# A change to a kernel

A Trainium2 kernel in Tile for eight cores. Each change is traced through the code before it is run; then its result is given, and at the end why.

## The reference

~~~python
import math
import jax, jax.numpy as jnp
from jax import lax
import numpy as np
D_MODEL = 1024
BATCH = 1
SEQ = 512
DEPTH = 1
CHUNK = 64
Q_BLOCK = 128
FOX_HEADS = 8
FOX_HEAD_DIM = 64
FOX_WIDTH = FOX_HEADS * FOX_HEAD_DIM
DIFF_HEADS = 4
DIFF_HALF_DIM = 64
DIFF_HEAD_DIM = 2 * DIFF_HALF_DIM
DIFF_WIDTH = DIFF_HEADS * DIFF_HEAD_DIM
MIX_WIDTH = FOX_WIDTH + DIFF_WIDTH
IN_COLS = 3 * FOX_WIDTH + FOX_HEADS + 3 * DIFF_WIDTH
PEER_HEADS = 8
PEER_N_KEYS = 128
PEER_N_EXPERTS = PEER_N_KEYS * PEER_N_KEYS
PEER_HALF_DIM = 128
PEER_QUERY_DIM = 2 * PEER_HALF_DIM
PEER_TOPK = 16
PEER_TOKEN_BLOCK = 128
RMS_EPS = 1e-6
kernel_name = "hybrid_fox_diffattn_peer_block"
def _rmsnorm(x, g):
    xf = x.astype(jnp.float32)
    y = xf * lax.rsqrt(jnp.mean(xf * xf, axis=-1, keepdims=True) + RMS_EPS)
    return (y * g.astype(jnp.float32)).astype(x.dtype)
def _alibi_slopes(n):
    return jnp.asarray([2.0 ** (-8.0 * (i + 1) / n) for i in range(n)], dtype=jnp.float32)
def _sweep(body, n_blocks):
    out = lax.map(body, jnp.arange(n_blocks))
    nb, b, h, qb, dv = out.shape
    return out.transpose(1, 0, 3, 2, 4).reshape(b, nb * qb, h * dv)
def _forgetting_attention(q, k, v, log_f):
    seq = q.shape[2]
    scale = FOX_HEAD_DIM ** -0.5
    c = jnp.cumsum(log_f, axis=-1)
    key_pos = jnp.arange(seq)
    def body(i):
        start = i * Q_BLOCK
        qb = lax.dynamic_slice_in_dim(q, start, Q_BLOCK, axis=2)
        cq = lax.dynamic_slice_in_dim(c, start, Q_BLOCK, axis=2)
        t = start + jnp.arange(Q_BLOCK)
        logits = (jnp.einsum('bhqd,bhkd->bhqk', qb, k).astype(jnp.float32) * scale
                  + (cq[..., :, None] - c[..., None, :]))
        mask = key_pos[None, :] <= t[:, None]
        p = jax.nn.softmax(jnp.where(mask, logits, -jnp.inf), axis=-1)
        return jnp.einsum('bhqk,bhkd->bhqd', p.astype(v.dtype), v)
    return _sweep(body, seq // Q_BLOCK)
def _differential_attention(q1, k1, q2, k2, v, lam, lambda_init, subln_g):
    seq = q1.shape[2]
    scale = DIFF_HALF_DIM ** -0.5
    slopes = _alibi_slopes(DIFF_HEADS)
    key_pos = jnp.arange(seq)
    def body(i):
        start = i * Q_BLOCK
        q1b = lax.dynamic_slice_in_dim(q1, start, Q_BLOCK, axis=2)
        q2b = lax.dynamic_slice_in_dim(q2, start, Q_BLOCK, axis=2)
        t = start + jnp.arange(Q_BLOCK)
        dist = jnp.abs(t[:, None] - key_pos[None, :]).astype(jnp.float32)
        alibi = -slopes[:, None, None] * dist[None]
        mask = (key_pos[None, :] // CHUNK) <= (t[:, None] // CHUNK)
        l1 = jnp.einsum('bhqd,bhkd->bhqk', q1b, k1).astype(jnp.float32) * scale + alibi
        l2 = jnp.einsum('bhqd,bhkd->bhqk', q2b, k2).astype(jnp.float32) * scale + alibi
        a1 = jax.nn.softmax(jnp.where(mask, l1, -jnp.inf), axis=-1)
        a2 = jax.nn.softmax(jnp.where(mask, l2, -jnp.inf), axis=-1)
        attn = a1 - lam * a2
        o = jnp.einsum('bhqk,bhkd->bhqd', attn.astype(v.dtype), v)
        return _rmsnorm(o, subln_g) * (1.0 - lambda_init)
    return _sweep(body, seq // Q_BLOCK)
def _peer(xn, w_q, sub_keys, u_tab, v_tab):
    b, s, d = xn.shape
    blocks = xn.reshape(-1, PEER_TOKEN_BLOCK, d)
    def body(xb):
        q = (xb @ w_q).reshape(PEER_TOKEN_BLOCK, PEER_HEADS, 2, PEER_HALF_DIM)
        sc = jnp.einsum('thpd,hpkd->thpk', q, sub_keys).astype(jnp.float32)
        s1, i1 = lax.top_k(sc[:, :, 0], PEER_TOPK)
        s2, i2 = lax.top_k(sc[:, :, 1], PEER_TOPK)
        cand = (s1[..., :, None] + s2[..., None, :]).reshape(PEER_TOKEN_BLOCK, PEER_HEADS, -1)
        cidx = (i1[..., :, None] * PEER_N_KEYS + i2[..., None, :]).reshape(PEER_TOKEN_BLOCK, PEER_HEADS, -1)
        top_s, pos = lax.top_k(cand, PEER_TOPK)
        eidx = jnp.take_along_axis(cidx, pos, axis=-1)
        g = jax.nn.softmax(top_s, axis=-1).astype(xb.dtype)
        u_sel = jnp.take(u_tab, eidx, axis=0)
        hid = jax.nn.gelu(jnp.einsum('thkd,td->thk', u_sel, xb), approximate=False) * g
        v_sel = jnp.take(v_tab, eidx, axis=0)
        return jnp.einsum('thk,thkd->td', hid, v_sel)
    return lax.map(body, blocks).reshape(b, s, d)
def setup_float32(seed: int = 0) -> dict:
    key = jax.random.key(0)
    ks = jax.random.split(key, 17)
    f32 = jnp.float32
    n = lambda k, shape, sc: jax.random.normal(k, shape, f32) * sc
    return {
        "x": n(ks[0], (BATCH, SEQ, D_MODEL), 1.0),
        "norm1_g": 1.0 + n(ks[1], (DEPTH, D_MODEL), 0.02),
        "w_in": n(ks[2], (DEPTH, D_MODEL, IN_COLS), D_MODEL ** -0.5),
        "b_f": 2.5 + n(ks[3], (DEPTH, FOX_HEADS), 0.5),
        "lambda_q1": n(ks[4], (DEPTH, DIFF_HALF_DIM), 0.1),
        "lambda_k1": n(ks[5], (DEPTH, DIFF_HALF_DIM), 0.1),
        "lambda_q2": n(ks[6], (DEPTH, DIFF_HALF_DIM), 0.1),
        "lambda_k2": n(ks[7], (DEPTH, DIFF_HALF_DIM), 0.1),
        "subln_g": 1.0 + n(ks[8], (DEPTH, DIFF_HEAD_DIM), 0.02),
        "w_out": n(ks[9], (DEPTH, MIX_WIDTH, D_MODEL), MIX_WIDTH ** -0.5),
        "norm2_g": 1.0 + n(ks[10], (DEPTH, D_MODEL), 0.02),
        "peer_w_q": n(ks[11], (DEPTH, D_MODEL, PEER_HEADS * PEER_QUERY_DIM), D_MODEL ** -0.5),
        "peer_sub_keys": n(ks[12], (DEPTH, PEER_HEADS, 2, PEER_N_KEYS, PEER_HALF_DIM), PEER_HALF_DIM ** -0.5),
        "peer_u": n(ks[13], (DEPTH, PEER_N_EXPERTS, D_MODEL), D_MODEL ** -0.5),
        "peer_v": n(ks[14], (DEPTH, PEER_N_EXPERTS, D_MODEL), 0.5),
        "final_g": 1.0 + n(ks[15], (D_MODEL,), 0.02),
    }
def reference_float32(x, norm1_g, w_in, b_f, lambda_q1, lambda_k1, lambda_q2, lambda_k2,
              subln_g, w_out, norm2_g, peer_w_q, peer_sub_keys, peer_u, peer_v, final_g):
    b, s, _ = x.shape
    split_pts = np.cumsum([FOX_WIDTH, FOX_WIDTH, FOX_WIDTH, FOX_HEADS, DIFF_WIDTH, DIFF_WIDTH])
    h = x
    for layer in range(DEPTH):
        xn = _rmsnorm(h, norm1_g[layer])
        proj = xn @ w_in[layer]
        qa, ka, va, fa, qb, kb, vb = jnp.split(proj, split_pts, axis=-1)
        heads_a = lambda t: t.reshape(b, s, FOX_HEADS, FOX_HEAD_DIM).transpose(0, 2, 1, 3)
        log_f = jax.nn.log_sigmoid((fa + b_f[layer]).astype(jnp.float32)).transpose(0, 2, 1)
        out_a = _forgetting_attention(heads_a(qa), heads_a(ka), heads_a(va), log_f)
        heads_b = lambda t: t.reshape(b, s, DIFF_HEADS, DIFF_HEAD_DIM).transpose(0, 2, 1, 3)
        qb_h, kb_h, vb_h = heads_b(qb), heads_b(kb), heads_b(vb)
        lambda_init = 0.8 - 0.6 * math.exp(-0.3 * layer)
        lam = (jnp.exp(jnp.sum(lambda_q1[layer].astype(jnp.float32) * lambda_k1[layer].astype(jnp.float32)))
               - jnp.exp(jnp.sum(lambda_q2[layer].astype(jnp.float32) * lambda_k2[layer].astype(jnp.float32)))
               + lambda_init)
        out_b = _differential_attention(
            qb_h[..., :DIFF_HALF_DIM], kb_h[..., :DIFF_HALF_DIM],
            qb_h[..., DIFF_HALF_DIM:], kb_h[..., DIFF_HALF_DIM:],
            vb_h, lam, lambda_init, subln_g[layer])
        mixed = jnp.concatenate([out_a, out_b], axis=-1)
        h = h + mixed @ w_out[layer]
        hn = _rmsnorm(h, norm2_g[layer])
        h = h + _peer(hn, peer_w_q[layer], peer_sub_keys[layer], peer_u[layer], peer_v[layer])
    return _rmsnorm(h, final_g)
_drawn_inputs = setup_float32
def setup_float32(seed=0):
    import zlib
    import numpy as np
    out = dict(_drawn_inputs(seed))
    spreads = {}
    factors = {}
    for name, (base, spread) in spreads.items():
        noise = np.random.default_rng([zlib.crc32(name.encode()), seed]).standard_normal(out[name].shape)
        drawn = base * np.exp(spread * noise) if base else spread * noise
        out[name] = __import__('jax').numpy.asarray(drawn.astype(out[name].dtype))
    for name, factor in factors.items():
        out[name] = (out[name] * factor).astype(out[name].dtype)
    return out
def setup_inputs():
    return {k: jnp.asarray(v).astype(jnp.bfloat16) for k, v in setup_float32(0).items()}
def reference(**inputs):
    out = reference_float32(**{k: v.astype(jnp.float32) for k, v in inputs.items()})
    return jax.tree.map(lambda v: v.astype(jnp.bfloat16), out)
~~~

## The kernel

This version passes the check below. Parts that the changes do not touch are left out, as marked.

~~~python
from concourse import mybir
import concourse.bass as bass
import ml_dtypes
import numpy as np
ALU = mybir.AluOpType
AF = mybir.ActivationFunctionType
BF = mybir.dt.bfloat16
F32 = mybir.dt.float32
U32 = mybir.dt.uint32
EPS = 1e-6
BIG = 3e38
NEG = -1e30
ALL = [list(range(8))]
RECTS = ((0, 1, 16), (1, 2, 8), (2, 4, 5), (4, 8, 3), (8, 16, 1))
NCAND = sum((b - a) * n for a, b, n in RECTS)
def input_shard_spec():
    s = ("core_a", "core_b", "hbm")
    return {
        "b_f": (None, s),
        "w_out": (None, None, s),
        "norm2_g": (None, s),
        "peer_w_q": (None, None, s),
        "peer_sub_keys": (None, s, None, None, None),
        "peer_u": (None, s, None),
        "peer_v": (None, s, None),
# ... lines 26 to 33 stand in the diff
    sel = np.zeros((128, 8, 128), np.float32)
    for k in range(8):
# ... lines 36 to 42 stand in the diff
        for tile, off, n in ((par, 0, 256), (3 - par, 256, 512)):
# ... lines 44 to 57 stand in the diff
def _kernel(tc, ins, outs):
    nc = tc.nc
    V, S, T, P = nc.vector, nc.scalar, nc.tensor, nc.gpsimd
    dram = {k: nc.inline_tensor(v, name="c_" + k) for k, v in _consts().items()}
    X = mybir.AxisListType.X
    def exchange(dst, src, pat, rearrange=False, **kw):
        with tc.collective(replica_groups=ALL, shared_outs=[dst], sems=1) as cc:
            kw["rearrange" if rearrange else "repeat"] = pat
            inc = cc.remote_dma_broadcast_einops(dst, src, remote_sem=cc.sems[0], **kw)
            cc.wait_inc(cc.sems[0], inc, acquire=[dst])
    AG = "R p f -> S p R f"
    with tc.sbuf_pool(name="sb", bufs=1) as sb, tc.psum_pool(name="ps", bufs=1) as ps:
        cnt = [0]
        def bank(tag="a", bufs=4, shape=(128, 512), dt=F32):
            cnt[0] += 1
            return ps.tile(list(shape), dt, name=f"ps{cnt[0]}", tag=tag, bufs=bufs)
        def f2(name, shape=(128, 512), dt=F32):
            cnt[0] += 1
            return sb.tile(list(shape), dt, name=f"{name}_{cnt[0]}", tag="f2", bufs=8)
        def big(name):
            return sb.tile([128, 8, 512], BF, name=name, tag="t8", bufs=4)
        def small(name, n, dt=F32, bufs=4):
# ... lines 80 to 89 stand in the diff
        rows = sb.tile([10, 128], BF, name="rows")
        S.dma_start(rows[0:8, :], ins["norm1_g"][0].rearrange("(k p) -> k p", p=128))
        P.dma_start(rows[8:9, :], ins["norm2_g"][0:1, :])
        P.dma_start(rows[9:10, :], ins["subln_g"][0:1, :])
        lamr = sb.tile([1, 4, 64], BF, name="lamr")
        for i, k in enumerate(("lambda_q1", "lambda_k1", "lambda_q2", "lambda_k2")):
            P.dma_start(lamr[:, i, :], ins[k][0:1, :])
        bfr = sb.tile([1, 1], BF, name="bfr")
        P.dma_start(bfr[:], ins["b_f"][0:1, :])
        fg8 = sb.tile([8, 128], BF, name="fg8")
        P.dma_start(fg8[:], ins["final_g"].rearrange("(k p) -> k p", p=128))
        W = sb.tile([128, 8, 577], BF, name="W", tag="w9", bufs=2)
        w = ins["w_in"][0]
        for o, src, n in ((0, pid * 64, 64), (64, pid * 64 + 512, 64), (384, pid * 64 + 1024, 64),
# ... lines 104 to 125 stand in the diff
        V.memset(onef[:], 1.0)
        epst = sb.tile([128, 1], F32, name="epst")
        V.memset(epst[:], EPS)
        pv = V.partition_id()
        iotj = sb.tile([128, 128, 16], BF, name="iotj")
        P.iota(iotj[:], [[1, 128], [0, 16]], base=0, channel_multiplier=0, allow_small_or_imprecise_dtypes=True)
        iotc = sb.tile([128, NCAND, 16], BF, name="iotc")
        P.iota(iotc[:], [[1, NCAND], [0, 16]], base=0, channel_multiplier=0, allow_small_or_imprecise_dtypes=True)
        pt = bank("s", 2)
# ... lines 135 to 142 stand in the diff
        for i in range(2):
            V.tensor_tensor(lj[:, i, :], lamr[:, 2 * i, :], lamr[:, 2 * i + 1, :], ALU.mult)
        V.tensor_reduce(l2[:], lj[:], X, ALU.add)
# ... lines 146 to 208 stand in the diff
            V.tensor_tensor_reduce(out=e[:, 0:n], in0=sp, in1=bias, scale=-0.125, scalar=BIG, op0=ALU.add, op1=ALU.min,
                                   accum_out=st[:, 0:1])
            S.activation(e[:, 0:n], e[:, 0:n], AF.Exp, scale=-1.0, bias=st[:, 0:1], accum_out=st[:, 1:2])
# ... lines 212 to 254 stand in the diff
            for kb in range(nb):
                T.transpose(tp[:, kb, :], pb[:, kb * 128:(kb + 1) * 128], ident)
            pd = sb.tile([128, 4, 128], BF, name=f"pd{s}", tag="pd", bufs=2)
# ... lines 258 to 276 stand in the diff
        ods = sb.tile([128, 256], BF, name="ods")
        S.activation(ods[:], od[:, 0:256], AF.Square)
        ssp = bank()
        T.matmul(ssp[:, 0:256], lhsT=ones[:], rhs=ods[:], start=True, stop=True)
        rsd = f2("rsd", (128, 256))
        rstd_of(rsd[:], ssp[:, 0:256], 1.0 / 128)
        ob = sb.tile([128, 256], BF, name="ob")
# ... lines 284 to 289 stand in the diff
        for r in range(8):
            for s in range(2):
                tile = r % 2 if s == 0 else 3 - r % 2
                T.matmul(hp[:, tile * 128:(tile + 1) * 128], lhsT=wod[:, r // 2, :], rhs=dg[:, r, s * 128:(s + 1) * 128],
                         start=False, stop=(r == 7), skip_group_check=True)
        hs = f2("hs")
        V.tensor_tensor(hs[:], hp[:], xT[:, bass.ds(pv, 1), :].rearrange("p a f -> p (a f)"), ALU.add)
        hg = sb.tile([128, 512], BF, name="hg")
        V.tensor_scalar(hg[:], hs[:], gcol[:, 8:9], None, ALU.mult)
        hsq = sb.tile([128, 512], BF, name="hsq")
        S.activation(hsq[:], hs[:], AF.Square)
        hgT = big("hgT")
        sp2 = bank("s", 2)
        T.matmul(sp2[0:1, :], lhsT=ones[:, 0:1], rhs=hsq[:], start=True, stop=True)
        ssr = f2("ssr", (1, 512))
        S.activation(ssr[:], sp2[0:1, :], AF.Copy)
# ... lines 306 to 316 stand in the diff
        for p in range(2):
            qp = bank()
            qps.append(qp)
            for k in range(8):
                T.matmul(qp[:], lhsT=wq[:, k, p * 128:(p + 1) * 128], rhs=hgT[:, k, :], start=(k == 0), stop=(k == 7))
            if p == 0:
                sp3 = bank("s", 2)
                T.matmul(sp3[:], lhsT=onef[0:8, :], rhs=ssg[:], start=True, stop=True)
                rb2 = f2("rb2")
                rstd_of(rb2[:], sp3[:], 1.0 / 1024)
                hn = sb.tile([128, 512], BF, name="hn")
                V.scalar_tensor_tensor(hn[:], hs[:], gcol[:, 8:9], rb2[:], ALU.mult, ALU.mult)
                hnT = big("hnT")
                exchange(hnT[:], hn[:], AG)
            S.activation(qhi[:, p, :], qp[:], AF.Copy)
            V.tensor_tensor(qlo[:, p, :], qp[:], qhi[:, p, :], ALU.subtract)
        rc2p = bank("g", 2)
        for tt in range(4):
            T.matmul(rc2p[:, tt:tt + 1], lhsT=rb2[0:1, tt * 128:(tt + 1) * 128], rhs=onef[0:1, 0:1], start=True, stop=True)
# ... lines 336 to 343 stand in the diff
            scs.append(sc)
            for h in range(2):
                sl = slice((pair * 2 + h) * 128, (pair * 2 + h + 1) * 128)
                for p in range(2):
                    T.matmul(sc[:, h, p, :], lhsT=qhi[:, p, sl], rhs=skT[:, p * 128:(p + 1) * 128], start=True, stop=False)
                    T.matmul(sc[:, h, p, :], lhsT=qlo[:, p, sl], rhs=skT[:, p * 128:(p + 1) * 128], start=False, stop=True)
        S.preload_act_table_set("gelu_and_others")
        st_ = [dict() for _ in range(4)]
        def route_a(qq):
            d = st_[qq]
            sc = scs[qq // 2][:, qq % 2]
            m = sb.tile([128, 2, 16], F32, name=f"m{qq}", tag="m", bufs=2)
            ix = sb.tile([128, 2, 16], U32, name=f"ix{qq}", tag="ix", bufs=2)
            tmp = sb.tile([128, 2, 128], F32, name=f"tm{qq}", tag="tm", bufs=2)
            for p in range(2):
                V.max(m[:, p, 0:8], sc[:, p, :])
            for p in range(2):
                V.match_replace(tmp[:, p, :], m[:, p, 0:8], sc[:, p, :], -BIG)
# ... lines 362 to 367 left out
            ca = small("ca", NCAND, bufs=2)
            ce = small("ce", NCAND, bufs=2)
            cd = sb.tile([128, 2, 16], F32, name=f"cd{qq}", tag="cd", bufs=2)
            def rects(eng, dst, src):
                o = 0
                for a, b, n in RECTS:
                    eng.tensor_tensor(dst[:, o:o + (b - a) * n].rearrange("p (a n) -> p a n", n=n),
                                      src[:, 0, a:b].unsqueeze(2).to_broadcast([128, b - a, n]),
                                      src[:, 1, 0:n].unsqueeze(1).to_broadcast([128, b - a, n]), ALU.add)
# ... lines 377 to 394 left out
            eq = sb.tile([128, NCAND, 16], BF, name=f"eq{qq}", tag="eqb", bufs=2)
            V.tensor_tensor(eq[:], iotc[:], tf[:].unsqueeze(1).to_broadcast([128, NCAND, 16]), ALU.is_equal)
            ep = sb.tile([128, NCAND, 16], F32, name=f"ep{qq}", tag="eq", bufs=2)
            P.tensor_tensor(ep[:], eq[:], ce[:].unsqueeze(2).to_broadcast([128, NCAND, 16]), ALU.mult)
            z = small("z", 2, bufs=2)
            pk = sb.tile([128, 3, 16], BF, name=f"pk{qq}", tag="pk", bufs=2)
            V.tensor_scalar(dd[:, 2, :], dd[:, 1, :], -1.0, 1.0, ALU.mult, ALU.add)
            V.reciprocal(dd[:, 2, :], dd[:, 2, :])
            V.scalar_tensor_tensor(dd[:, 3, :], dd[:, 1, :], 1.0, dd[:, 2, :], ALU.add, ALU.mult, accum_out=z[:, 0:1])
            V.reciprocal(z[:, 1:2], z[:, 0:1])
            V.tensor_scalar(pk[:, 2, :], dd[:, 3, :], z[:, 1:2], None, ALU.mult)
            d.update(ep=ep, pk=pk)
        def route_b(qq):
            ep, pk = st_[qq]["ep"], st_[qq]["pk"]
            code = small("co", 16, U32, 2)
            with nc.allow_low_precision(reason="one nonzero integer below 2**14 per row"):
                V.tensor_reduce(code[:], ep[:].rearrange("p c k -> p k c"), X, ALU.add)
            ij = sb.tile([128, 2, 16], U32, name=f"ij{qq}", tag="ij", bufs=2)
# ... lines 413 to 415 left out
        def send_routes(qq):
            tp = bank("g", 2, (128, 4, 128), BF)
            T.transpose(tp[0:48, 0, :], st_[qq]["pk"][:].rearrange("p a b -> p (a b)"), ident)
            pkT = sb.tile([48, 128], BF, name=f"pkT{qq}", tag="pkT", bufs=2)
            S.activation(pkT[:], tp[0:48, 0, :], AF.Copy)
            own = sb.tile([128, 3, 16], BF, name=f"own{qq}", tag="own", bufs=2)
            exchange(own[:].rearrange("p a b -> p (a b)"), pkT[:], "R (w k) (S u) -> S (R k) (w u)", True, sizes=dict(u=16, k=16))
            st_[qq]["own"] = own
        def onehots(qq):
            own = st_[qq]["own"]
            def bc(i):
                return own[:, i, :].unsqueeze(1).to_broadcast([128, 128, 16])
            AB = sb.tile([128, 2, 128, 16], BF, name=f"AB{qq}", tag="w9", bufs=2)
            A, B = AB[:, 0], AB[:, 1]
            V.tensor_tensor(A, iotj[:], bc(0), ALU.is_equal)
# ... lines 431 to 450 stand in the diff
            for k in range(8):
                T.matmul(hh[:], lhsT=UT[i // 4][:, k, (i % 4) * 128:(i % 4 + 1) * 128], rhs=hnT[:, k, :], start=(k == 0), stop=(k == 7))
            S.activation(hid[i // 8][:, i % 8, :], hh[:], AF.Gelu)
        def gate_hidden(qq, z):
            gv = st_[qq]["Gr"][:].rearrange("p R (i u) -> p i R u", u=16)
            hv = hid[z][:, :, qq * 128:(qq + 1) * 128].rearrange("p i (R u) -> p i R u", R=8)
            V.tensor_tensor(hv, hv, gv[:, z * 8:(z + 1) * 8], ALU.mult)
# ... lines 458 to 464 stand in the diff
            exchange(hown[:].rearrange("p a b -> p (a b)"), hts[:], "R (S u) f -> S (R u) f", True, sizes=dict(u=16))
            return hown
        def outputs(qq, half):
            sl = slice(qq * 128, (qq + 1) * 128)
            hl = slice(half * 512, (half + 1) * 512)
            if half == 0:
                st_[qq]["os"] = f2("os", (128, 1024), BF)
                st_[qq]["rv"] = f2("rv", (128, 1024), BF)
            osb, rv = st_[qq]["os"], st_[qq]["rv"]
            ov = bank()
            for i in range(16):
                T.matmul(ov[:], lhsT=hid[i // 8][:, i % 8, sl], rhs=Vt[i // 4][:, i % 4, hl], start=(i == 0), stop=(i == 15))
            S.activation(osb[:, hl], ov[:], AF.Copy)
            if qq == 3:
# ... lines 479 to 486 stand in the diff
                T.matmul(pr[:, 0:128], lhsT=sel[:, s, :], rhs=rv[:, s * 128:(s + 1) * 128], start=(s == 0), stop=(s == 7))
            h2 = small("h2", 128, bufs=2)
            V.tensor_tensor(h2[:], pr[:, 0:128], hown[:, qq, :], ALU.add)
# ... lines 490 to 497 stand in the diff
            yg = f2("yg", (128, 1024), BF)
            exchange(yg[:], y[:], "R (s u) d -> S (R u) (s d)", sizes=dict(u=16))
            nc.sync.dma_start(outs[0][0][sl, :], yg[:])
        scores(0)
        scores(1)
        fgp = bank("g", 2)
        T.matmul(fgp[:, 0:128], lhsT=exp8, rhs=fg8[:], start=True, stop=True)
        fgs = sb.tile([128, 128], F32, name="fgs")
        S.activation(fgs[:], fgp[:, 0:128], AF.Copy)
        hown = residual()
        def hid_range(a, b):
            for i in range(a, b):
                hidden(i)
# ... lines 511 to 559 stand in the diff
~~~

## The check

Each version is built for the chip and then run in the instruction-level simulator with its race detector on. The run must end, and the outputs must be finite and agree with the reference within bounds. A version can fail by a data race, a semaphore race, a deadlock, NaN or inf, wrong values, a read of memory that it has not written, or a refusal by the build. The simulator fills memory that was never written with NaN and refuses most reads of bytes that still belong to an earlier tile. Tile gives a tile its slot at its first write; tiles of one tag take their slots in the order in which the code first writes them, while other ready work may be reordered; a deadlock over slots is found when the kernel is built.

## Change 1, to the kernel above

~~~diff
--- before.py
+++ after.py
@@ -26,8 +26,8 @@
     }
 def _consts():
     bf = ml_dtypes.bfloat16
-    t = np.arange(512)
-    tri = np.where(t[None, :] >= np.arange(128)[:, None], -8.0, 0.0).astype(np.float32)
+    t = np.arange(128)
+    tri = np.where(t[None, :] >= t[:, None], -8.0, 0.0).astype(np.float32)
     neg = np.where(np.arange(128)[None, :] > np.arange(128)[:, None], NEG, 0.0).astype(bf)
     u = np.arange(128) % 16
     s = np.arange(128) // 16
@@ -36,7 +36,7 @@
         for p in range(128):
             sel[p, k, 16 * k + p % 16] = 1.0
     exp8 = (s[None, :] == np.arange(8)[:, None]).astype(bf)
-    dbias = np.zeros((8, 128, 768), np.float32)
+    dbias = np.zeros((8, 128, 768), np.float16)
     for r in range(8):
         head, par = r // 2, r % 2
         slope = 2.0 ** (-2 * (head + 1))
@@ -44,14 +44,13 @@
             q = tile * 128 + np.arange(128)[:, None]
             k = np.arange(n)[None, :]
             b = -8.0 * slope * np.abs(q - k)
-            dbias[r, :, off:off + n] = np.where(k // 64 <= q // 64, b, NEG)
+            dbias[r, :, off:off + n] = np.where(k // 64 <= q // 64, b, -np.inf)
     m2 = (u[:, None] == u[None, :]).astype(np.float32) / 1024.0
     cb = np.zeros((128, 384), bf)
     cb[:, 0:128] = np.eye(128)
     cb[:, 128:256] = neg
     cb[0:8, 256:384] = exp8
-    cf = np.concatenate([tri, np.eye(128, dtype=np.float32), m2], axis=1).astype(np.float32)
-    return dict(cb=cb, cf=cf, sel=sel.astype(bf), dbias=dbias)
+    return dict(cb=cb, tri=tri, m2=m2, sel=sel.astype(bf), dbias=dbias)
 def kernel(tc, ins, outs):
     with tc.manual_schedule():
         _kernel(tc, ins, outs)
@@ -80,10 +79,10 @@
             cnt[0] += 1
             return sb.tile([128, n], dt, name=f"{name}_{cnt[0]}", tag=name, bufs=bufs)
         S.preload_act_table_set("natural_log_exp_and_others")
+        xT = big("xT")
+        for tt in range(2):
+            nc.sync.dma_start(xT[:, :, tt * 256:(tt + 1) * 256], ins["x"][0][tt * 256:(tt + 1) * 256, :], transpose=True)
         pid = nc.sync.partition_id()
-        xT = big("xT")
-        for tt in range(4):
-            nc.sync.dma_start(xT[:, :, tt * 128:(tt + 1) * 128], ins["x"][0][tt * 128:(tt + 1) * 128, :], transpose=True)
         cb = sb.tile([128, 384], BF, name="cb")
         S.dma_start(cb[:], dram["cb"][:, :])
         ident, neg, exp8 = cb[:, 0:128], cb[:, 128:256], cb[0:8, 256:384]
@@ -104,22 +103,35 @@
                           (448, (pid // 2) * 128 + 2568, 128), (576, pid + 1536, 1),
                           (256, (pid // 2) * 128 + 2056, 128), (128, (pid // 2) * 128 + 1544, 128)):
             nc.sync.dma_start(W[:, :, o:o + n], w[:, bass.ds(src, n)].rearrange("(k p) c -> p k c", p=128))
-        cf = sb.tile([128, 768], F32, name="cf")
-        nc.sync.dma_start(cf[:], dram["cf"][:, :])
-        tri, identf, m2 = cf[:, 0:512], cf[:, 512:640], cf[:, 640:768]
-        dbias = sb.tile([128, 768], F32, name="dbias", tag="eq", bufs=2)
+        tri = sb.tile([128, 128], F32, name="tri")
+        nc.sync.dma_start(tri[:], dram["tri"][:, :])
+        dbias = sb.tile([128, 768], mybir.dt.float16, name="dbias", tag="eqb", bufs=2)
         nc.sync.dma_start(dbias[:], dram["dbias"][bass.ds(pid, 1)].rearrange("a p f -> (a p) f"))
+        wof = sb.tile([64, 8, 128], BF, name="wof")
+        nc.sync.dma_start(wof[:], ins["w_out"][0][0:512, :].rearrange("(h p) c -> p h c", p=64))
+        wod = sb.tile([128, 4, 128], BF, name="wod")
+        nc.sync.dma_start(wod[:], ins["w_out"][0][512:1024, :].rearrange("(h p) c -> p h c", p=128))
         skT = sb.tile([128, 256], BF, name="skT")
         nc.sync.dma_start(skT[:], ins["peer_sub_keys"][0, 0].rearrange("a k c -> (a k) c"), transpose=True)
         UT = [sb.tile([128, 8, 512], BF, name=f"UT{r}", tag="uv", bufs=5) for r in range(4)]
         for r in range(4):
             nc.sync.dma_start(UT[r][:], ins["peer_u"][0][r * 512:(r + 1) * 512, :], transpose=True)
-        wof = sb.tile([64, 8, 128], BF, name="wof")
-        nc.sync.dma_start(wof[:], ins["w_out"][0][0:512, :].rearrange("(h p) c -> p h c", p=64))
-        wod = sb.tile([128, 4, 128], BF, name="wod")
-        nc.sync.dma_start(wod[:], ins["w_out"][0][512:1024, :].rearrange("(h p) c -> p h c", p=128))
         wq = sb.tile([128, 8, 256], BF, name="wq")
-        nc.sync.dma_start(wq[:], ins["peer_w_q"][0].rearrange("(k p) c -> p k c", p=128))
+        def load_wq():
+            V.memset(wq[:, :, 0:1], 0.0)
+            nc.sync.dma_start(wq[:], ins["peer_w_q"][0].rearrange("(k p) c -> p k c", p=128))
+        sel = sb.tile([128, 8, 128], BF, name="sel")
+        m2 = sb.tile([128, 128], F32, name="m2")
+        Vt = [sb.tile([128, 4, 1024], BF, name=f"Vt{r}", tag="uv", bufs=5) for r in range(4)]
+        def load_v(r):
+            if r == 0:
+                V.memset(Vt[0][:, :, 0:1], 0.0)
+            for j in range(4):
+                i = r * 4 + j
+                nc.sync.dma_start(Vt[r][:, j, :], ins["peer_v"][0][i * 128:(i + 1) * 128, :])
+            if r == 0:
+                nc.sync.dma_start(sel[:], dram["sel"][:, :, :])
+                nc.sync.dma_start(m2[:], dram["m2"][:, :])
         ones = sb.tile([128, 128], BF, name="ones")
         V.memset(ones[:], 1.0)
         onef = sb.tile([128, 128], F32, name="onef")
@@ -135,8 +147,44 @@
         T.matmul(pt[:, 0:10], lhsT=rows[:], rhs=ident[0:10, 0:10], start=True, stop=True)
         gcol = sb.tile([128, 10], F32, name="gcol")
         V.tensor_copy(gcol[:], pt[:, 0:10])
-        sgcol = sb.tile([128, 1], F32, name="sgcol")
-        V.tensor_scalar(sgcol[:], gcol[:, 9:10], 1.0 - 0.2, None, ALU.mult)
+        junk = bank("g", 2)
+        def keep_warm(n):
+            for _ in range(n):
+                T.matmul(junk[:], lhsT=ones[:], rhs=warm[:], start=True, stop=True)
+        warm = sb.tile([128, 512], BF, name="warm")
+        V.memset(warm[:], 0.0)
+        def rstd_of(out, src, scale):
+            S.activation(out, src, AF.Ln, bias=epst[0:out.shape[0], :], scale=scale)
+            S.activation(out, out, AF.Exp, scale=-0.5)
+        sq = big("sq")
+        rbp = bank("s", 2)
+        rb = f2("rb")
+        xg = big("xg")
+        keep_warm(10)
+        for tt in range(2):
+            sl = slice(tt * 256, (tt + 1) * 256)
+            V.tensor_tensor(sq[:, :, sl], xT[:, :, sl], xT[:, :, sl], ALU.mult)
+            for k in range(8):
+                T.matmul(rbp[:, sl], lhsT=ones[:], rhs=sq[:, k, sl], start=(k == 0), stop=(k == 7))
+        for k in range(8):
+            if k % 3 == 2:
+                S.activation(xg[:, k, :], xT[:, k, :], AF.Copy, scale=gcol[:, k:k + 1])
+            else:
+                V.tensor_scalar(xg[:, k, :], xT[:, k, :], gcol[:, k:k + 1], None, ALU.mult)
+        rstd_of(rb[:], rbp[:], 1.0 / 1024)
+        identf = sb.tile([128, 128], F32, name="identf")
+        pqk = bank()
+        for k in range(8):
+            T.matmul(pqk[:], lhsT=W[:, k, 0:128], rhs=xg[:, k, :], start=(k == 0), stop=(k == 7))
+        rcp = bank("g", 2)
+        for tt in range(4):
+            T.matmul(rcp[:, tt:tt + 1], lhsT=rb[0:1, tt * 128:(tt + 1) * 128], rhs=onef[0:1, 0:1], start=True, stop=True)
+        rc = sb.tile([128, 4], F32, name="rc")
+        V.tensor_copy(rc[:], rcp[:, 0:4])
+        qT = sb.tile([64, 512], BF, name="qT")
+        kT = sb.tile([64, 512], BF, name="kT")
+        V.tensor_tensor(qT[:], pqk[0:64, :], rb[0:64, :], ALU.mult)
+        V.tensor_tensor(kT[:], pqk[64:128, :], rb[64:128, :], ALU.mult)
         lv = sb.tile([1, 2], F32, name="lv")
         lj = sb.tile([1, 2, 64], F32, name="lj")
         l2 = sb.tile([1, 2], F32, name="l2")
@@ -146,63 +194,53 @@
         S.activation(l2[:], l2[:], AF.Exp)
         V.scalar_tensor_tensor(lv[:, 0:1], l2[:, 0:1], 0.8 - 0.6, l2[:, 1:2], ALU.add, ALU.subtract)
         V.tensor_copy(lv[:, 1:2], bfr[:])
-        def rstd_of(out, src, scale):
-            S.activation(out, src, AF.Ln, bias=epst[0:out.shape[0], :], scale=scale)
-            S.activation(out, out, AF.Exp, scale=-0.5)
-        sq = big("sq")
-        rbp = bank("s", 2)
-        rb = f2("rb")
-        for tt in range(4):
-            sl = slice(tt * 128, (tt + 1) * 128)
-            V.tensor_tensor(sq[:, :, sl], xT[:, :, sl], xT[:, :, sl], ALU.mult)
-            for k in range(8):
-                T.matmul(rbp[:, sl], lhsT=ones[:], rhs=sq[:, k, sl], start=(k == 0), stop=(k == 7))
-        xg = big("xg")
-        for k in range(8):
-            if k % 3 == 2:
-                S.activation(xg[:, k, :], xT[:, k, :], AF.Copy, scale=gcol[:, k:k + 1])
-            else:
-                V.tensor_scalar(xg[:, k, :], xT[:, k, :], gcol[:, k:k + 1], None, ALU.mult)
-        rstd_of(rb[:], rbp[:], 1.0 / 1024)
-        pqk = bank()
-        for k in range(8):
-            T.matmul(pqk[:], lhsT=W[:, k, 0:128], rhs=xg[:, k, :], start=(k == 0), stop=(k == 7))
-        rcp = bank("g", 2)
-        T.matmul(rcp[:, 4:6], lhsT=onef[0:1, :], rhs=lv[:], start=True, stop=True)
-        for tt in range(4):
-            T.matmul(rcp[:, tt:tt + 1], lhsT=rb[0:1, tt * 128:(tt + 1) * 128], rhs=onef[0:1, 0:1], start=True, stop=True)
-        rc = sb.tile([128, 6], F32, name="rc")
-        V.tensor_copy(rc[:], rcp[:, 0:6])
-        lam, bfc = rc[:, 4:5], rc[:, 5:6]
-        qT = sb.tile([64, 512], BF, name="qT")
-        kT = sb.tile([64, 512], BF, name="kT")
-        V.tensor_tensor(qT[:], pqk[0:64, :], rb[0:64, :], ALU.mult)
-        V.tensor_tensor(kT[:], pqk[64:128, :], rb[64:128, :], ALU.mult)
-        vv = sb.tile([128, 4, 192], BF, name="vv")
+        sgcol = sb.tile([128, 1], F32, name="sgcol")
+        V.tensor_scalar(sgcol[:], gcol[:, 9:10], 1.0 - 0.2, None, ALU.mult)
+        vv = sb.tile([128, 4, 256], BF, name="vv")
+        V.memset(vv[:, :, 192:256], 1.0)
         zf = sb.tile([128, 4], F32, name="zf")
+        lvp = bank("g", 2)
+        lvb = sb.tile([128, 2], F32, name="lvb")
+        lam, bfc = lvb[:, 0:1], lvb[:, 1:2]
         for tt in range(4):
             pvf = bank()
             for k in range(8):
                 T.matmul(pvf[:, 0:193], lhsT=xg[:, k, tt * 128:(tt + 1) * 128], rhs=W[:, k, 384:577], start=(k == 0), stop=(k == 7))
-            S.activation(vv[:, tt, :], pvf[:, 0:192], AF.Copy, scale=rc[:, tt:tt + 1])
+            if tt == 0:
+                T.matmul(lvp[:, 0:2], lhsT=onef[0:1, :], rhs=lv[:], start=True, stop=True)
+                V.tensor_copy(lvb[:], lvp[:, 0:2])
             V.tensor_scalar(zf[:, tt:tt + 1], pvf[:, 192:193], rc[:, tt:tt + 1], bfc, ALU.mult, ALU.add)
+            S.activation(vv[:, tt, 0:192], pvf[:, 0:192], AF.Copy, scale=rc[:, tt:tt + 1])
         az = sb.tile([128, 4], F32, name="az")
         V.scalar_tensor_tensor(az[:], zf[:], -1.0, zf[:], ALU.mult, ALU.max)
         S.activation(az[:], az[:], AF.Exp, scale=-1.0)
         S.activation(az[:], az[:], AF.Ln, bias=1.0)
-        lf = sb.tile([128, 4], F32, name="lf")
-        V.scalar_tensor_tensor(lf[:], zf[:], 0.0, az[:], ALU.min, ALU.subtract)
+        lf = sb.tile([128, 7], F32, name="lf")
+        V.scalar_tensor_tensor(lf[:, 0:4], zf[:], 0.0, az[:], ALU.min, ALU.subtract)
+        V.tensor_scalar(lf[:, 4:5], lf[:, 0:1], -8.0, None, ALU.mult)
+        for i in (1, 2):
+            V.scalar_tensor_tensor(lf[:, 4 + i:5 + i], lf[:, i:i + 1], -8.0, lf[:, 3 + i:4 + i], ALU.mult, ALU.add)
         pdk = bank()
         for k in range(8):
             T.matmul(pdk[:], lhsT=W[:, k, 256:384], rhs=xg[:, k, :], start=(k == 0), stop=(k == 7))
-        kd = sb.tile([128, 512], BF, name="kd")
+        pdq = bank()
+        for k in range(8):
+            T.matmul(pdq[:], lhsT=W[:, k, 128:256], rhs=xg[:, k, :], start=(k == 0), stop=(k == 7))
         cp = bank("s", 2)
         for tt in range(4):
-            T.matmul(cp[:, tt * 128:512], lhsT=lf[:, tt:tt + 1].to_broadcast([128, 128]), rhs=tri[:, 0:512 - tt * 128],
-                     start=(tt == 0), stop=(tt == 3), skip_group_check=True)
+            sl = slice(tt * 128, (tt + 1) * 128)
+            T.matmul(cp[:, sl], lhsT=lf[:, tt:tt + 1].to_broadcast([128, 128]), rhs=tri[:], start=True, stop=(tt == 0))
+            if tt:
+                T.matmul(cp[:, sl], lhsT=lf[:, 3 + tt:4 + tt].to_broadcast([128, 128]), rhs=onef[:], start=False, stop=True)
+        kd = sb.tile([128, 512], BF, name="kd")
+        qd = sb.tile([128, 2, 128], BF, name="qd")
+        sl0 = (pv % 2) * 128
+        sl1 = 384 - (pv % 2) * 128
         gate = f2("gate")
+        V.tensor_tensor(kd[:], pdk[:], rb[:], ALU.mult)
+        V.tensor_tensor(qd[:, 0, :], pdq[:, bass.ds(sl0, 128)], rb[:, bass.ds(sl0, 128)], ALU.mult)
+        V.tensor_tensor(qd[:, 1, :], pdq[:, bass.ds(sl1, 128)], rb[:, bass.ds(sl1, 128)], ALU.mult)
         V.tensor_copy(gate[:], cp[:])
-        V.tensor_tensor(kd[:], pdk[:], rb[:], ALU.mult)
         def softmax_exp(sp, bias, n, name):
             e = f2("e" + name)
             st = small("st", 4, bufs=8)
@@ -212,43 +250,43 @@
             return e, st
         pT = sb.tile([128, 4, 512], BF, name="pT", tag="Gs", bufs=2)
         fes = []
+        sps = []
         for tt in range(4):
             n = (tt + 1) * 128
             sp = bank()
             T.matmul(sp[:, 0:n], lhsT=qT[:, tt * 128:n], rhs=kT[:, 0:n], start=True, stop=False, skip_group_check=True)
             T.matmul(sp[:, tt * 128:n], lhsT=ident, rhs=neg, start=False, stop=True, skip_group_check=True)
-            fes.append(softmax_exp(sp[:, 0:n], gate[:, 0:n], n, f"f{tt}"))
-        pdq = bank("s", 2)
-        for k in range(8):
-            T.matmul(pdq[:], lhsT=W[:, k, 128:256], rhs=xg[:, k, :], start=(k == 0), stop=(k == 7))
-        qd = sb.tile([128, 2, 128], BF, name="qd")
-        sl0 = (pv % 2) * 128
-        sl1 = 384 - (pv % 2) * 128
-        V.tensor_tensor(qd[:, 0, :], pdq[:, bass.ds(sl0, 128)], rb[:, bass.ds(sl0, 128)], ALU.mult)
-        V.tensor_tensor(qd[:, 1, :], pdq[:, bass.ds(sl1, 128)], rb[:, bass.ds(sl1, 128)], ALU.mult)
-        def fox_norm(tt):
-            e, st = fes[tt]
+            sps.append(sp)
+        dsp = {}
+        for s_, n, tag in ((1, 512, "s"), (0, 256, "g")):
+            for c in range(2):
+                dsp[s_, c] = bank(tag, 2)
+                T.matmul(dsp[s_, c][:, 0:n], lhsT=qd[c * 64:(c + 1) * 64, s_, :], rhs=kd[c * 64:(c + 1) * 64, 0:n], start=True, stop=True)
+        for tt in range(4):
             n = (tt + 1) * 128
-            V.reciprocal(st[:, 2:3], st[:, 1:2])
-            pb = small("pb", 512, BF, 3)
-            V.tensor_scalar(pb[:, 0:n], e[:, 0:n], st[:, 2:3], None, ALU.mult)
-            tp = bank("g", 2, (128, 4, 128), BF)
+            e = f2(f"ef{tt}")
+            st = small("st", 4, bufs=8)
+            V.tensor_tensor_reduce(out=e[:, 0:n], in0=sps[tt][:, 0:n], in1=gate[:, 0:n], scale=-0.125, scalar=BIG, op0=ALU.add, op1=ALU.min,
+                                   accum_out=st[:, 0:1])
+            pb = small("pb", 512, BF, 4)
+            S.activation(pb[:, 0:n], e[:, 0:n], AF.Exp, scale=-1.0, bias=st[:, 0:1])
+            fes.append(pb)
+        dfs = {}
+        for s_, n, off in ((1, 512, 256), (0, 256, 0)):
+            for c in range(2):
+                dfs[s_, c] = softmax_exp(dsp[s_, c][:, 0:n], dbias[:, off:off + n], n, f"d{s_}{c}")
+        def fox_transpose(tt):
+            tp = bank("a", 4, (128, 4, 128), BF)
             for kb in range(tt + 1):
-                T.transpose(tp[:, kb, :], pb[:, kb * 128:(kb + 1) * 128], ident)
-            S.activation(pT[:, 0:tt + 1, tt * 128:n], tp[:, 0:tt + 1, :], AF.Copy)
-        dfs = {}
-        def diff_scores(s, n, off):
-            for c in range(2):
-                sp = bank()
-                T.matmul(sp[:, 0:n], lhsT=qd[c * 64:(c + 1) * 64, s, :], rhs=kd[c * 64:(c + 1) * 64, 0:n], start=True, stop=True)
-                dfs[s, c] = softmax_exp(sp[:, 0:n], dbias[:, off:off + n], n, f"d{s}{c}")
+                T.transpose(tp[:, kb, :], fes[tt][:, kb * 128:(kb + 1) * 128], ident)
+            V.tensor_copy(pT[:, 0:tt + 1, tt * 128:(tt + 1) * 128], tp[:, 0:tt + 1, :])
         def diff_combine(s, n):
             (e1, s1), (e2, s2) = dfs[s, 0], dfs[s, 1]
             V.reciprocal(s1[:, 2:3], s1[:, 1:2])
             V.reciprocal(s2[:, 2:3], s2[:, 1:2])
             V.tensor_tensor(s2[:, 3:4], s2[:, 2:3], lam, ALU.mult)
             V.tensor_scalar(e2[:, 0:n], e2[:, 0:n], s2[:, 3:4], None, ALU.mult)
-            pb = small("pb", 512, BF, 3)
+            pb = small("pb", 512, BF, 4)
             V.scalar_tensor_tensor(pb[:, 0:n], e1[:, 0:n], s1[:, 2:3], e2[:, 0:n], ALU.mult, ALU.subtract)
             nb = n // 128
             tp = bank("g", 2, (128, 4, 128), BF)
@@ -258,19 +296,21 @@
             S.activation(pd[:, 0:nb, :], tp[:, 0:nb, :], AF.Copy)
             for kb in range(nb):
                 T.matmul(od[:, s * 128:(s + 1) * 128], lhsT=vv[:, kb, 64:192], rhs=pd[:, kb, :], start=(kb == 0), stop=(kb == nb - 1))
-        for tt in range(3):
-            fox_norm(tt)
-        diff_scores(1, 512, 256)
-        fox_norm(3)
-        diff_scores(0, 256, 0)
-        op = bank("s", 2)
+        for tt in range(4):
+            fox_transpose(tt)
+        op, oz = bank(), bank()
         for kb in range(4):
             T.matmul(op[0:64, kb * 128:512], lhsT=vv[:, kb, 0:64], rhs=pT[:, kb, kb * 128:512], start=(kb == 0), stop=(kb == 3),
                      skip_group_check=True)
+            T.matmul(oz[0:64, kb * 128:512], lhsT=vv[:, kb, 192:256], rhs=pT[:, kb, kb * 128:512], start=(kb == 0), stop=(kb == 3),
+                     skip_group_check=True)
         oa = sb.tile([64, 512], BF, name="oa")
-        V.tensor_copy(oa[:], op[0:64, :])
+        ozs = f2("ozs")
+        V.reciprocal(ozs[0:64, :], oz[0:64, :])
+        V.tensor_tensor(oa[:], op[0:64, :], ozs[0:64, :], ALU.mult)
         fg = big("foxg")
         exchange(fg[0:64], oa[:], AG)
+        load_wq()
         od = bank("s", 2)
         diff_combine(1, 512)
         diff_combine(0, 256)
@@ -284,6 +324,7 @@
         V.scalar_tensor_tensor(ob[:], od[:, 0:256], sgcol[:, 0:1], rsd[:], ALU.mult, ALU.mult)
         dg = sb.tile([128, 8, 256], BF, name="dg", tag="Gr", bufs=4)
         exchange(dg[:], ob[:], AG)
+        V.tensor_copy(identf[:], ident)
         hp = bank()
         for r in range(8):
             T.matmul(hp[:], lhsT=wof[:, r, :], rhs=fg[0:64, r, :], start=(r == 0), stop=False, skip_group_check=True)
@@ -306,11 +347,6 @@
         ssg = f2("ssg", (8, 512))
         exchange(hgT[:], hg[:], AG)
         exchange(ssg[:], ssr[:], "R p f -> S (R p) f")
-        Vt = [sb.tile([128, 4, 1024], BF, name=f"Vt{r}", tag="uv", bufs=5) for r in range(4)]
-        def load_v(r):
-            for j in range(4):
-                i = r * 4 + j
-                nc.sync.dma_start(Vt[r][:, j, :], ins["peer_v"][0][i * 128:(i + 1) * 128, :])
         qhi = sb.tile([128, 2, 512], BF, name="qhi")
         qlo = sb.tile([128, 2, 512], BF, name="qlo")
         qps = []
@@ -336,8 +372,6 @@
         rc2 = sb.tile([128, 4], F32, name="rc2")
         V.tensor_scalar(rc2[:], rc2p[:, 0:4], 0.5, None, ALU.mult)
         load_v(0)
-        sel = sb.tile([128, 8, 128], BF, name="sel")
-        nc.sync.dma_start(sel[:], dram["sel"][:, :, :])
         scs = []
         def scores(pair):
             sc = bank("s", 2, (128, 2, 2, 128))
@@ -431,20 +465,20 @@
             V.tensor_tensor(B, iotj[:], bc(1), ALU.is_equal)
             V.tensor_tensor(A, A, bc(2), ALU.mult)
             st_[qq]["AB"] = (A, B)
-        def gates(qq):
+        def gates(qq, cs):
             A, B = st_[qq]["AB"]
-            Gs = sb.tile([128, 128, 16], BF, name=f"Gs{qq}", tag="Gs", bufs=2)
-            for c in range(4):
+            if 0 in cs:
+                st_[qq]["Gs"] = sb.tile([128, 128, 16], BF, name=f"Gs{qq}", tag="Gs", bufs=2)
+            Gs = st_[qq]["Gs"]
+            for c in cs:
                 gp = bank("g", 2, (128, 4, 128))
                 for u in range(4):
                     T.matmul(gp[:, u, :], lhsT=B[:, :, c * 4 + u], rhs=A[:, :, c * 4 + u], start=True, stop=True)
-                if c % 2 == 0:
-                    S.activation(Gs[:, :, c * 4:(c + 1) * 4], gp[:].rearrange("p u i -> p i u"), AF.Copy)
-                else:
-                    V.tensor_copy(Gs[:, :, c * 4:(c + 1) * 4], gp[:].rearrange("p u i -> p i u"))
-            Gr = sb.tile([128, 8, 256], BF, name=f"Gr{qq}", tag="Gr", bufs=4)
-            exchange(Gr[:], Gs[:].rearrange("p (c i) u -> p c (i u)", c=8), "R p S f -> S p R f", True)
-            st_[qq]["Gr"] = Gr
+                S.activation(Gs[:, :, c * 4:(c + 1) * 4], gp[:].rearrange("p u i -> p i u"), AF.Copy)
+            if 3 in cs:
+                Gr = sb.tile([128, 8, 256], BF, name=f"Gr{qq}", tag="Gr", bufs=4)
+                exchange(Gr[:], Gs[:].rearrange("p (c i) u -> p c (i u)", c=8), "R p S f -> S p R f", True)
+                st_[qq]["Gr"] = Gr
         hid = [big("hid0"), big("hid1")]
         def hidden(i):
             hh = bank()
@@ -458,7 +492,7 @@
         def residual():
             htp = bank()
             for qq in range(4):
-                T.transpose(htp[:, qq * 128:(qq + 1) * 128], hs[:, qq * 128:(qq + 1) * 128], identf)
+                T.transpose(htp[:, qq * 128:(qq + 1) * 128], hs[:, qq * 128:(qq + 1) * 128], identf[:])
             hts = f2("hts")
             S.activation(hts[:], htp[:], AF.Copy)
             hown = sb.tile([128, 4, 128], F32, name="hown")
@@ -479,8 +513,7 @@
                 exchange(rv[:, hl], osb[:, hl], "R (S u) d -> S (R u) d", True, sizes=dict(u=16))
             elif half == 1:
                 exchange(rv[:], osb[:], "R (S u) d -> S (R u) d", True, sizes=dict(u=16))
-        def finish(qq):
-            sl = slice(qq * 128, (qq + 1) * 128)
+        def finish_a(qq):
             rv = st_[qq]["rv"]
             pr = bank("s", 2)
             for s in range(8):
@@ -490,8 +523,12 @@
             s2 = small("s2", 2, bufs=2)
             jk = small("jk", 128, bufs=2)
             S.activation(jk[:], h2[:], AF.Square, accum_out=s2[:, 0:1])
+            st_[qq].update(h2=h2, s2=s2)
+        def finish_b(qq):
+            sl = slice(qq * 128, (qq + 1) * 128)
+            h2, s2 = st_[qq]["h2"], st_[qq]["s2"]
             pm = bank("s", 2)
-            T.matmul(pm[:, 0:1], lhsT=m2, rhs=s2[:, 0:1], start=True, stop=True)
+            T.matmul(pm[:, 0:1], lhsT=m2[:], rhs=s2[:, 0:1], start=True, stop=True)
             rstd_of(s2[:, 1:2], pm[:, 0:1], 1.0)
             y = small("y", 128, BF, 2)
             V.scalar_tensor_tensor(y[:], h2[:], s2[:, 1:2], fgs[:], ALU.mult, ALU.mult)
@@ -511,49 +548,59 @@
                 if i in (3, 7, 11):
                     load_v(i // 4 + 1)
         route_a(0)
-        hid_range(0, 4)
+        hid_range(0, 5)
         route_b(0)
         send_routes(0)
         route_a(1)
-        hid_range(4, 7)
+        hid_range(5, 8)
         route_b(1)
+        onehots(0)
+        hid_range(8, 9)
         send_routes(1)
-        onehots(0)
-        hid_range(7, 9)
-        gates(0)
+        gates(0, (0, 1))
+        hid_range(9, 10)
+        gates(0, (2, 3))
         route_a(2)
-        hid_range(9, 12)
+        hid_range(10, 13)
         route_b(2)
+        gate_hidden(0, 0)
+        onehots(1)
         send_routes(2)
-        onehots(1)
-        gate_hidden(0, 0)
-        hid_range(12, 14)
-        gates(1)
+        hid_range(13, 14)
+        gates(1, (0, 1))
+        hid_range(14, 15)
+        gates(1, (2, 3))
         route_a(3)
-        hid_range(14, 16)
+        hid_range(15, 16)
+        gate_hidden(0, 1)
+        S.preload_act_table_set("natural_log_exp_and_others")
         route_b(3)
-        S.preload_act_table_set("natural_log_exp_and_others")
-        send_routes(3)
-        gate_hidden(0, 1)
         onehots(2)
         outputs(0, 0)
-        gates(2)
+        send_routes(3)
         for z in range(2):
             gate_hidden(1, z)
+        gates(2, (0, 1))
+        outputs(0, 1)
+        gates(2, (2, 3))
         onehots(3)
-        outputs(0, 1)
-        gates(3)
         outputs(1, 0)
-        finish(0)
+        gates(3, (0, 1))
         for z in range(2):
             gate_hidden(2, z)
         outputs(1, 1)
+        finish_a(0)
+        gates(3, (2, 3))
         outputs(2, 0)
-        finish(1)
+        finish_b(0)
         for z in range(2):
             gate_hidden(3, z)
         outputs(2, 1)
+        finish_a(1)
         outputs(3, 0)
-        finish(2)
+        finish_b(1)
+        finish_a(2)
         outputs(3, 1)
-        finish(3)
+        finish_b(2)
+        finish_a(3)
+        finish_b(3)
~~~

### Trace

1. Hunks in order.
 - `_consts`: `tri` becomes 128 by 128; `dbias` becomes float16 with `-np.inf` masks; `cf` is replaced by `tri` and `m2`.
 - Loads: `xT` in two transposes; `dbias` moves from tag "eq" to "eqb"; `wof`/`wod` move earlier; `load_wq` and `load_v` gain memsets; `sel` and `m2` load in `load_v(0)`.
 - Front: `junk` (tag "g"), `warm`, the norm block moves up; `lvp`/`lvb` replace `rcp[:, 4:6]`; `vv` grows to 256 columns; `lf` to 7.
 - Attention: `cp` is rebuilt; `pdq` goes to tag "a"; Fox is normalised by `oz`; `dsp` takes "s" and "g"; `pb` has 4 buffers.
 - Later: `identf` is copied from `ident`; `gates(qq, cs)`; `finish` is split; the tail is reordered.

2. Cumulative gate: does the rebuilt `cp` equal the old prefix? `lf[:, 4:5]` is -8·lf0; the loop gives column 5 = -8·lf1 + column 4 and column 6 = -8·lf2 + column 5. For tt=0 one matmul covers columns 0:128. For tt=1, `lf[:, 3 + tt:4 + tt]` is column 4 against `onef`, summing all of block 0. For tt=3 it is column 6, blocks 0 to 2. All seven columns are written first. Each `start=True` clears the bank's bits but not its data, as the Trainium skill's PSUM page says; the following `start=False` touches only the slice just written, whose bits are set. Finished slices get no further matmul, so the values are right.

3. Is `dbias` in float16 exact? The bias is -8·slope·distance, with factors 2, 0.5, 0.125, 0.03125 and distances up to 511: at most nine or ten significant bits, so exact.

4. Does `-np.inf` produce NaN? `scale=-0.125` on score plus -inf gives +inf in `e`. The min against `BIG` ignores it, and each row holds at least its own allowed chunk, so `st[:, 0:1]` is finite. `AF.Exp` with `scale=-1.0` gets -inf, and the ScalarE page lists exp of -inf as 0. `e2` is scaled by a finite value and stays 0. No inf minus inf and no inf times zero occurs; the mask no longer passes through a matmul. Infinities do exist in `dbias` and transiently in `e`. The printed check demands finite outputs; whether intermediate infinities are refused is not printed. This remains a risk, not a traced NaN.

5. Fox normalisation: `pb` holds exp of shifted logits, at most 1, with diagonal-block masked entries 0 through `neg`. `pT` is written for kb ≤ tt, and the product reads only `pT[:, kb, kb * 128:512]`, which those copies cover. `oz` uses `vv[:, kb, 192:256]`, memset to 1.0, so each of its 64 rows is the key sum. The kb=0 trip starts all 512 columns in both `op` and `oz`; kb=3 adds to 384:512. `V.reciprocal` reads one PSUM operand; the multiply reads `op` from PSUM and `ozs` from SBUF, so each has at most one PSUM input. The unused `st` columns of Fox are not read.

6. PSUM tag "a", four slots: `pqk`, `pvf` 0 to 3, `pdk`, `pdq`, `sps` 0 to 3, four Fox `tp`, `op`, `oz`, `ssp`, `hp`. `pvf` 3 needs `pqk`, already read by `qT`/`kT`. `sps` 2 and 3 need `pdk` and `pdq`, read by `kd` and both `qd` writes earlier. The Fox `tp` tiles need `sps`, read by the reduce loop. `op` and `oz` need `tp` 0 and 1, copied out. No slot is wanted before its previous readers in code order.

7. Tags "s" and "g". "s": `pt`, `rbp`, `cp`, `dsp[1,0]`, `dsp[1,1]`, `od`. `rbp` is consumed by `rstd_of`, `cp` by the `gate` copy, both before. "g": `junk`, `rcp`, `lvp`, `dsp[0,0]`, `dsp[0,1]`, then the diff `tp`. `junk` has only TensorE writers, all before `lvp`; `rcp` is copied to `rc` and `lvp` to `lvb` before the `dsp` writes. The row halves c=0 and c=1 write separate tiles, so the row-tile bank collision does not arise.

8. Tag "f2", eight slots: `rb`, `gate`, four `ef`, `d10`, `d11` fill it. `d00` wants `rb`, last read by `qd`; `d01` wants `gate`, last read by the fourth Fox reduce. `ozs` wants `ef0`, read by its Exp. `hs` is twelfth from zero; the twentieth tile comes long after `residual()`. "pb": the fifth writer is `diff_combine`, after `fox_transpose(0)`. "st" has eight users for eight slots.

9. Load ordering. Could a memset deadlock the sync queue? `wq` has its own slot, and its memset follows `oa` on VectorE, which needs only earlier loads. `Vt[0]` is the fifth "uv" tile, so it needs no release; `Vt[1]` follows `hidden(3)`, the last reader of `UT[0]`. `wq` is fully written before its matmuls; `sel` and `m2` before `finish_a(0)` and `finish_b(0)`. `identf` is written before `residual()`. `dbias` at 1536 bytes fits the "eqb" slot of 54·32 = 1728 bytes.

10. `lvb`: at tt=0 the matmul of `lv` and the copy precede the `zf` line that reads `bfc`; `lv` is complete by then. `warm` is set before `keep_warm(10)`.

11. Tail order. `onehots(0)` precedes `send_routes(1)` but follows `send_routes(0)`, which sets `own`. `send_routes(2)` wants `own` 0, read by `onehots(0)`; `send_routes(3)` wants `own` 1, read by `onehots(1)`. `onehots(2)` wants `AB` 0, finished by `gates(0, (2, 3))`; `onehots(3)` follows all of `gates(1, ...)`. Each `gates` pair creates `Gs` at c=0 and exchanges after c=3. `gate_hidden(0, 0)` comes when `hid` 0 to 12 exist; `gate_hidden(0, 1)` follows `hidden(15)`.

12. Does the earlier table preload break a Gelu? All `hidden` calls end at `hid_range(15, 16)` before it, and `route_a(3)` too. `route_b` prints VectorE work; its lines 413 to 415 are left out. Copy and Square remain usable since the cheap functions sit in every set.

13. Split finish: `st_[qq].update(h2=h2, s2=s2)` feeds `finish_b`; at most one pair is open at a time, within two buffers. `finish_a(3)` follows `outputs(3, 1)`.

14. Space: `cf` gives back 3072 bytes; `tri`, `m2`, `identf` take 1536, `warm` 1024, `vv` 512, `pb` 1024: about 1 KiB of growth.

15. Weighing: no ordering, slot or value fault was found. The riskiest new access is the reduce over infinite `dbias`, closed numerically by `AF.Exp, scale=-1.0`, which sends it to 0. The residual doubt is a check on intermediate infinities. A pass is the likelier forecast.

Verdict before the run: it passes the check (chance of passing: 74 in 100).

### Result

The version produced NaN or inf.

~~~text
concourse.bass_interp.WorkerFailure: Worker process crashed during simulation: 1 (exit code 1), 2 (exit code 1), 3 (exit code 1), 4 (exit code 1), 5 (exit code 1), 6 (exit code 1), 7 (exit code 1), 8 (exit code 1)
Worker 1 raised bass_rust.NonfiniteError: c_dbias has 24576 nonfinite elements, 25%
(The other workers' errors are in this exception's `raised`, and on stderr.)
~~~

## Trying a fix

Step 4 left open whether infinities are refused; they are, in the constant `c_dbias`. One core's 128 by 768 slice holds 64·(192 + 128) + 64·64 = 24576 `-np.inf` entries, 25% of 98304. The mask must be finite in float16, which `NEG` = -1e30 is not; -60000.0 is.

~~~diff
--- before.py
+++ after.py
@@ -45,5 +45,5 @@
             k = np.arange(n)[None, :]
             b = -8.0 * slope * np.abs(q - k)
-            dbias[r, :, off:off + n] = np.where(k // 64 <= q // 64, b, -np.inf)
+            dbias[r, :, off:off + n] = np.where(k // 64 <= q // 64, b, -60000.0)
     m2 = (u[:, None] == u[None, :]).astype(np.float32) / 1024.0
     cb = np.zeros((128, 384), bf)
~~~

The value -60000 is a multiple of 32 inside float16's range. Times -0.125 it gives 7500 in `e`, far above any allowed entry, so the row minimum is unchanged and `AF.Exp` underflows to 0. No tile, slot or byte count changes. The run stopped at this load, so a later fault in the reordered tags or exchanges may still be hidden; the trace's other steps make that less likely. Chance of passing: 82 in 100.

The patched version passed the check.

The run shows that a finite mask is accepted and that the check found no second fault; the patched version was not run on a chip. The patch takes the infinities out of the constant, adds no order and gives up no part of the change: `dbias` stays float16 in tag "eqb". By the kernel's arithmetic a masked entry ends as weight 0 with either mask, so the patch does not change the result. The message names no instruction, but its count is that of one core's slice, which the DMA into `dbias` reads; the whole table held eight times as many infinities. No other printed constant holds an infinity.

## Why change 1 failed

The rule that decides is the check's: NaN or inf is a failure, and the simulator applies it to data on the way as well as to outputs. Before the change these lines were protected by the finite `NEG` in a float32 `dbias`. In the kernel's arithmetic -inf becomes +inf, loses the min, and exp of -inf is 0 by the ScalarE page. On a chip nothing printed shows harm: only the checker objects.

The trace in hindsight. Step 4 met the place and kept it as a risk. It wrote "The printed check demands finite outputs; whether intermediate infinities are refused is not printed". The printed check does ask for finite outputs, but it also lists "NaN or inf" among the failures without limiting it to outputs. The step followed the arithmetic to a finite result and let that outweigh the doubt. Its remark that "the mask no longer passes through a matmul" is false as a difference: `dbias` was the `in1` operand of the reduce on VectorE before the change too. Step 15 repeated this doubt with the words "closed numerically" and named the reduce as the riskiest new access, although the DMA of the constant meets the infinities first. Step 3 checked float16 only for the finite biases and left the mask value to step 4. The counts in steps 8 and 14 (the `hs` index and about 1 KiB of growth) hold on recount, and the patched version's pass showed no second fault.

To carry over. When a change puts an infinity into a kernel's data, by writing it or by a cast to a dtype that cannot hold the value, check whether the simulator accepts nonfinite data at the first read, apart from whether the arithmetic ends finite.
